# A change to a kernel

A Trainium2 kernel in Tile. Each change is traced through the code before it is run; then its result is given, and at the end why.

## The inputs

From the reference program:

~~~python
D_MODEL = 2048
BATCH = 1
SEQ = 256
DEPTH = 2
PLE_DIM = 256
N_EVEN = (DEPTH + 1) // 2
N_ODD = DEPTH // 2
DN_ALPHA = (2.0 * DEPTH) ** 0.25
DN_BETA = (8.0 * DEPTH) ** -0.25
LN_EPS = 1e-5
RMS_EPS = 1e-6
A_HEADS = 16
A_HEAD_DIM = 64
A_WIDTH = A_HEADS * A_HEAD_DIM
A_W_LORA = 96
A_A_LORA = 96
A_G_LORA = 256
A_GN_EPS = 64e-5
A_SPLITS = (A_WIDTH, A_WIDTH, A_WIDTH, A_W_LORA, A_A_LORA, A_G_LORA)
A_COLS = sum(A_SPLITS)
B_HEADS = 8
B_HEAD_DIM = 128
B_WIDTH = B_HEADS * B_HEAD_DIM
B_CONV = 4
B_CHUNK = 64
B_SPLITS = (B_WIDTH, B_WIDTH, B_WIDTH, B_WIDTH, B_HEADS, B_HEADS)
C_HEADS = 32
C_HEAD_DIM = 64
C_WIDTH = C_HEADS * C_HEAD_DIM
C_GROUPS = 4
C_STATE = 128
C_CONV = 4
C_CHUNK = 128
C_XBC = C_WIDTH + 2 * C_GROUPS * C_STATE
D_WIDTH = 2048
D_BLOCKS = 16
D_BLOCK_DIM = D_WIDTH // D_BLOCKS
D_CONV = 4
LRU_C = 8.0
D_FF = 5632
FFN_CONV = 3
EVEN_SPLITS = A_SPLITS + B_SPLITS
EVEN_IN = sum(EVEN_SPLITS)
EVEN_OUT = A_WIDTH + B_WIDTH
ODD_IN = sum(ODD_SPLITS)
~~~

The reference program's inputs, by name, type and shape:

~~~text
x: float32 [1, 256, 2048]
p: float32 [2, 1, 256, 256]
ln1_g: float32 [2, 2048]
ln1_b: float32 [2, 2048]
ln2_g: float32 [2, 2048]
ln2_b: float32 [2, 2048]
ffn_up: float32 [2, 2048, 11264]
ffn_conv_w: float32 [2, 3, 11264]
ffn_conv_b: float32 [2, 11264]
ffn_down: float32 [2, 5632, 2048]
ple_proj: float32 [2, 256, 2048]
ple_norm_g: float32 [2, 2048]
ple_gate_w: float32 [2, 2048, 2048]
ple_gate_b: float32 [2, 2048]
even_w_in: float32 [1, 2048, 7632]
even_w_out: float32 [1, 2048, 2048]
rwkv_mu: float32 [1, 3520]
rwkv_w0: float32 [1, 1024]
rwkv_w2: float32 [1, 96, 1024]
rwkv_a0: float32 [1, 1024]
rwkv_a2: float32 [1, 96, 1024]
rwkv_g2: float32 [1, 256, 1024]
rwkv_k_k: float32 [1, 1024]
rwkv_k_a: float32 [1, 1024]
rwkv_r_k: float32 [1, 16, 64]
rwkv_gn_g: float32 [1, 16, 64]
rwkv_gn_b: float32 [1, 16, 64]
gdn_conv_w: float32 [1, 4, 3072]
gdn_A_log: float32 [1, 8]
gdn_dt_bias: float32 [1, 8]
gdn_norm_g: float32 [1, 128]
odd_w_in: float32 [1, 2048, 9248]
odd_w_out: float32 [1, 4096, 2048]
mamba_conv_w: float32 [1, 4, 3072]
mamba_conv_b: float32 [1, 3072]
mamba_dt_bias: float32 [1, 32]
mamba_A_log: float32 [1, 32]
mamba_D: float32 [1, 32]
mamba_norm_g: float32 [1, 2048]
lru_conv_w: float32 [1, 4, 2048]
lru_conv_b: float32 [1, 2048]
lru_wa: float32 [1, 16, 128, 128]
lru_ba: float32 [1, 2048]
lru_wx: float32 [1, 16, 128, 128]
lru_bx: float32 [1, 2048]
lru_lambda: float32 [1, 2048]
~~~

## The kernel

This version passes the check below. Parts that the changes do not touch are left out, as marked.

~~~python
from collections import deque
from contextlib import ExitStack
import numpy as np
import concourse.bass as bass
import concourse.tile as tile
from concourse import mybir
F32 = mybir.dt.float32
F32R = mybir.dt.float32r
AF = mybir.ActivationFunctionType
ALU = mybir.AluOpType
AX = mybir.AxisListType
PSUM = bass.MemoryType.PSUM
DRAM = bass.MemoryType.DRAM
D = 2048
S = 256
NH = 0.6065306597126334
GN_EPS = 64e-5
DFF = 5632
NFF = DFF // 128
ALPHA = 4.0 ** 0.25
LN_EPS = 1e-5
RMS_EPS = 1e-6
WSHAPES = {
# ... lines 24 to 37 left out
def panels(w, blocks):
    k = w.shape[0]
    out = np.stack([w[:, b] for b in blocks])
    n, width = out.shape[0], out.shape[2]
    return np.ascontiguousarray(out.reshape(n, k // 256, 2, 128, width).transpose(0, 1, 3, 2, 4))
def halves(w, blocks):
    k = w.shape[0]
    out = np.stack([w[:, x] for b in blocks for x in (b[: len(b) // 2], b[len(b) // 2:])])
    n, width = out.shape[0], out.shape[2]
    return np.ascontiguousarray(out.reshape(n, k // 512, 2, 2, 128, width).transpose(0, 1, 4, 2, 3, 5).reshape(n, k // 512, 128, 2, 2 * width))
def span(a, n, w=512):
    return [np.arange(a + i * w, a + (i + 1) * w) for i in range(n)]
class Pack:
    def __init__(self):
        self.at, self.cols, self.n = {}, [], 0
    def add(self, name, v):
        v = np.asarray(v, np.float32)
        if v.ndim == 1:
            v = v.reshape(-1, 128).T
        assert v.shape[0] == 128
        self.at[name] = self.n
        self.cols.append(v)
        self.n += v.shape[1]
    def array(self):
        return np.ascontiguousarray(np.concatenate(self.cols, 1))
def rows128(v):
    o = np.zeros((128, 1), np.float32)
    o[: len(v), 0] = v
    return o
CW = {"reset": 256, "nstrict": 128, "incl": 128, "heads": 2}
MW = {"att": 256, "l32": 64, "u32": 64}
def where(widths, name):
    a = 0
    for k, w in widths.items():
        if k == name:
            return a, a + w
        a += w
def constants():
    p, q = np.arange(128)[:, None], np.arange(128)[None]
    reset = np.ones((128, 256), np.float32)
    reset[:, ::128] = 0
    f = {"reset": reset, "nstrict": -1.0 * (q > p), "incl": q >= p, "heads": p // 64 == np.arange(2)[None]}
    r, c = p % 64, np.arange(64)[None]
    l32 = (r // 32 == c // 32) & (r % 32 >= 16) & (c % 32 < 16)
    u32 = (r // 32 == c // 32) & (r % 32 < 16) & (c % 32 >= 16)
    m = {"att": np.concatenate([q > p, q >= p], 1), "l32": l32, "u32": u32}
    return (np.concatenate([f[k].astype(np.float32) for k in CW], 1), np.concatenate([m[k].astype(np.float32) for k in MW], 1))
# ... lines 85 to 96 left out
    al, be = 3520 + 4104, 3520 + 4096
# ... lines 98 to 143 left out
def region(ap):
    name = ap.tensor.name
    if ap.space == PSUM:
        return name, 0, 128, 0, 1
    dims = ap.ap
    if ap.space == DRAM:
        return name, 0, 1, ap.offset, ap.offset + sum(s * (n - 1) for s, n in dims) + 1
    pitch, n = dims[0]
    p, f = divmod(ap.offset, pitch)
    return name, p, p + n, f, f + sum(s * (m - 1) for s, m in dims[1:]) + 1
def overlap(a, b):
    return a[1] < b[2] and b[1] < a[2] and a[3] < b[4] and b[3] < a[4]
class Op:
    def __init__(self, x, name, a, k):
        self.x, self.name, self.a, self.k = x, name, a, k
        out = [q for q in (k.get("out", a[0] if a else None), k.get("accum_out")) if q is not None]
        self.wr = [region(q) for q in out]
        self.rd = [region(q) for q in (*a, *k.values()) if hasattr(q, "tensor") and not any(q is o for o in out)]
        self.cost = x.cost(name, a, k)
        self.take = self.give = 0
        self.tile = None
        if name == "matmul" and a[1].dtype == F32 and free(a[1]) <= 64:
            self.tile = a[1].start_partition(), a[0].start_partition()
    def names(self):
        return {q[0] for q in (*self.rd, *self.wr)}
class Engine:
    def __init__(self, m, eng, cost):
        self.m, self.eng, self.cost, self.t, self.table = m, eng, cost, 0.0, None
    def __getattr__(self, name):
        def call(*a, **k):
            op = Op(self, name, a, k)
            if self.m.rec is None:
                self.m.run(op)
            else:
                self.m.rec.append(op)
        return call
def free(ap):
    n = 1
    for x in ap.shape[1:]:
        n *= x
    return n
def pe_cost(name, a, k):
    if name == "transpose":
        return 109
    n = free(a[0])
    if a[1].dtype == F32R:
        return max(107, n / 2.4) + 2
    return max(210 if free(a[1]) > 64 else 84, n / 0.6) + 4
def dve_cost(name, a, k):
    n = max(free(x) for x in a[:2] if hasattr(x, "shape"))
    fast = name in ("tensor_copy", "tensor_scalar") and a[0].space != PSUM and a[1].space != PSUM
    ptr = sum(hasattr(x, "tensor") for x in a[2:3 if name[0] == "s" else 4]) if "scalar" in name else 0
    return 70 + n * (6 if name == "reciprocal" else 0.52 if fast else 1.04) + 60 * ptr
TABLES = {AF.Exp: {"exp"}, AF.Sigmoid: {"sigmoid"}, AF.Silu: {"silu"}, AF.Sqrt: {"sqrt"}, AF.Gelu_apprx_tanh: {"gelu"},
          AF.Tanh: {"exp", "sigmoid", "silu", "gelu"}}
def act_cost(name, a, k):
    return (50 if a[1].space == PSUM else 93) + 0.833 * free(a[0]) + 93 * sum(hasattr(k.get(x), "tensor") for x in ("scale", "bias")) + 93 * ("accum_out" in k)
def pool_cost(name, a, k):
    if name == "dma_start":
        return 1000
    if k.get("op") == ALU.pow:
        return 100 + 166 * free(a[0])
    return 100 + 0.9 * free(a[0])
def sync_cost(name, a, k):
    return 450
LAT = 190.0
class Task:
    def __init__(self, gen, prio=0.0):
        self.gen, self.prio = gen, prio
        self.ops, self.stages, self.over = deque(), 0, False
    def released(self):
        return self.over and not self.ops or self.stages > 1 or self.stages == 1 and not self.ops
class Scheduler:
    SLACK, NSIDE, NPQ = 900.0, 4, 4
    def __init__(self, nc):
        for n, c in (("tensor", pe_cost), ("vector", dve_cost), ("scalar", act_cost), ("gpsimd", pool_cost), ("sync", sync_cost)):
            setattr(self, n, Engine(self, getattr(nc, n), c))
        self.rec = None
        self.busy = set()
        self.written, self.read = {}, {}
        self.dma = 0.0
        self.posts, self.sides = [], []
        self.slots = [0.0] * self.NPQ
        self.pq = set()
# ... lines 228 to 242 left out
    def switch(self, op):
        s = TABLES.get(op.a[2]) if op.x is self.scalar and op.name == "activation" else None
        return s is not None and self.scalar.table not in s
    def run(self, op, t=None):
        x = op.x
        t = self.start(op) if t is None else t
        if self.switch(op):
            t += 1283
            self.scalar.table = min(TABLES[op.a[2]])
        if x is self.tensor:
            if op.tile is None or op.tile in self.busy:
# ... lines 254 to 266 left out
        for q in op.wr:
            for d in (self.written, self.read):
                d[q[0]] = [w for w in d.get(q[0], ()) if not (q[1] <= w[0][1] and w[0][2] <= q[2] and q[3] <= w[0][3] and w[0][4] <= q[4])]
            self.written[q[0]].append((q, end, x))
        for q in op.rd:
            l = self.read.setdefault(q[0], [])
            l[:] = [w for w in l if w[0] != q or w[2] is not x]
            l.append((q, end, x))
        if op.take:
            self.slots.sort()
# ... lines 277 to 279 left out
    def head(self, task):
        while not task.ops and not task.over:
            self.rec = []
            r = next(task.gen, "end")
# ... lines 284 to 313 left out
                    if not task.stages and n >= self.NSIDE:
                        continue
                op = self.head(task)
                if op is not None:
                    yield task, op
                elif task.over:
                    l.remove(task)
                if l is self.sides:
                    n += task.stages > 0 and not task.over
    def pick(self, now=None):
        best = None
        cand = []
        for task, op in self.tasks():
            t = self.start(op)
            if t is None or now is not None and t > (now if op.x is self.tensor else now + self.SLACK):
                continue
            cand.append((t, task, op))
        if now is None:
            u = min((c for c in cand if c[1].prio < 0), key=lambda c: c[1].prio, default=None)
            if u is not None:
                cand = [c for c in cand if c is u or c[0] + c[2].cost <= u[0]]
        for t, task, op in cand:
            key = t + task.prio + 1283 * self.switch(op)
            if best is None or key < best[0]:
                best = key, t, task, op
        return best
    def issue(self, best):
        _, t, task, op = best
        task.ops.popleft()
        self.run(op, t)
    def fill(self):
        while True:
            best = self.pick(self.tensor.t)
            if best is None:
                return
            self.issue(best)
    def need(self, cond):
        while not cond():
            best = self.pick()
            if best is None:
                assert cond(), "nothing left to issue"
                return
            self.issue(best)
class Wide:
    def __init__(self, u):
        self.u = u
    def parts(self, k):
        return self.u[k][:, 0:256], self.u[k][:, 256:512]
class Trunk(Scheduler):
    def __init__(self, ctx, tc, h, at, out, wlist):
        super().__init__(tc.nc)
        self.nc, self.h, self.at, self.out = self, h, at, out
        nc = self
        self.wlist = wlist
        self.wq = {key: i for i, key in enumerate(wlist)}
        self.n_dma = self.n_hi = self.n_lo = 0
        self.wt, self.wraw, self.names = {}, {}, {}
        self.loads = deque()
        pool = lambda name, bufs, **kw: ctx.enter_context(tc.tile_pool(name=name, bufs=bufs, **kw))
        self.cst = pool("cst", 1)
        self.wpool = pool("wp", 1)
        self.big = pool("big", self.NBIG)
        self.tmp = pool("tmp", 1)
        self.pm = pool("pm", 4, space=PSUM)
        self.pqp = pool("pq", self.NPQ, space=PSUM)
        self.dram = pool("dr", 1, space=DRAM)
        self.x1 = self.dram.tile([S, D], F32, name="x1")
        self.panel = 0
        self.done, self.used = {}, {}
        self.ident = self.cst.tile([128, 128], F32, name="ident")
        self.pk = self.cst.tile([128, h["pk"].shape[1]], F32, name="pk")
        self.cc = self.cst.tile([128, h["cst"].shape[1]], F32, name="cc")
        self.mhalf = self.cst.tile([128, 1], F32, name="mhalf")
        nc.gpsimd.memset(self.mhalf, -0.5)
        self.ones = self.cst.tile([128, 128], F32, name="ones")
        nc.gpsimd.memset(self.ones, 1.0)
    def col(self, name, j=0, n=128):
        c = self.at[name] + j
        return self.pk[:n, c:c + 1]
    def con(self, name):
        a, b = where(CW, name)
        return self.cc[:, a:b]
    def msk(self, name):
        a, b = where(MW, name)
        return self.mm[:, a:b]
    def unit(self, name, dt=F32):
        return self.big.tile([128, 512], dt, tag="u", name=name)
    def small(self, name, w):
        return self.tmp.tile([128, w], F32, tag=f"sm{w}", bufs=12, name=name)
    def psq(self, name):
        t = self.pqp.tile([128, 512], F32, tag="pq", name=name)
        self.pq.add(t.tensor.name)
        return t
    def hilo(self, hi, lo, src):
        self.scalar.copy(hi, src)
        self.vector.tensor_tensor(lo, src, hi.bitcast(F32), op=ALU.subtract)
    def mark(self, key):
        self.done[key] = self.done.get(key, 0) + 1
    def counted(self, key, gen):
        yield from gen
        yield
        self.mark(key)
    def have(self, key, n=1):
        return lambda: self.done.get(key, 0) >= n
    def until(self, key, n=1):
        while self.done.get(key, 0) < n:
            yield "wait"
    def take(self, name, n):
        while self.used.get(name, 0) >= n:
            yield "wait"
        self.used[name] = self.used.get(name, 0) + 1
    def give(self, name):
        self.used[name] -= 1
    PF, SP, NBIG, LATE = 4, 4, 73, 4
    def granule(self, between=None):
        name, p, g = self.wlist[self.n_dma]
        w = WSHAPES[name][2]
        t = self.wpool.tile([128, 2, 512], F32, tag="wr", bufs=self.PF, name="wr")
        self.follow(t, "wr", self.PF)
        if between:
            self.sync.dma_start(out=t[:, 0, :w], in_=self.h[name][p, g][:, 0])
            between()
            self.sync.dma_start(out=t[:, 1, :w], in_=self.h[name][p, g][:, 1])
        else:
            self.sync.dma_start(out=t[:, :, :w], in_=self.h[name][p, g])
        self.wraw[self.n_dma] = t
        self.n_dma += 1
        if self.n_dma > 8 and self.loads:
            self.loads.popleft()()
    def follow(self, t, tag, n):
        names = self.names.setdefault(tag, [])
        if len(names) >= n:
            end = max(w[1] for d in (self.written, self.read) for w in d.get(names[-n], ()))
            self.written[t.tensor.name] = [((t.tensor.name, 0, 128, 0, 1 << 20), end, None)]
        names.append(t.tensor.name)
    def ahead(self, j):
        n = 2 * len(self.wlist)
        while self.n_hi < min(n, j + self.SP + 2):
            i = self.n_hi // 2
            while self.n_dma < min(len(self.wlist), i + self.PF):
                self.granule()
            r = self.wraw[i][:, self.n_hi % 2, :WSHAPES[self.wlist[i][0]][2]]
            hi = self.wpool.tile([128, 512], F32R, tag="wh", bufs=self.SP + 2, name="wh")[:, :r.shape[1]]
            self.follow(hi, "wh", self.SP + 2)
            self.scalar.copy(hi, r)
            self.wt[self.n_hi] = [hi, r]
            self.n_hi += 1
        while self.n_lo < min(n, j + self.SP + 1):
            hi, r = self.wt[self.n_lo]
            lo = self.wpool.tile([128, 512], F32R, tag="wl", bufs=self.SP + 1, name="wl")[:, :r.shape[1]]
            self.follow(lo, "wl", self.SP + 1)
            self.vector.tensor_tensor(lo, r, hi.bitcast(F32), op=ALU.subtract)
            self.wt[self.n_lo][1] = lo
            self.n_lo += 1
    def weights(self, name, p, k):
        j = 2 * self.wq[name, p, k // 2] + k % 2
        self.ahead(j)
        self.wraw.pop(j // 2 - 1, None)
        return self.wt.pop(j)
    def post(self, gen, prio=0.0):
        t = Task(gen, prio)
        t.panel = self.panel
        self.posts.append(t)
    def urge(self, gen, prio=-500.0):
        t = Task(gen, prio)
        t.panel = None
        self.posts.append(t)
    def also(self, gen):
        t = Task(gen, 100.0)
        t.panel = None
        self.posts.append(t)
    def side(self, gen, prio=200.0):
        self.sides.append(Task(gen, prio))
    def next_panel(self, n):
        old = [t for t in self.posts if t.panel is not None and t.panel <= self.panel + n - 4]
        self.panel += n
        prio = [t.prio for t in old]
        for t in old:
            t.prio = min(t.prio, -2000.0)
        self.need(lambda: all(t.released() for t in old))
        for t, x in zip(old, prio):
            t.prio = min(x, 0.0)
    def bank(self, name):
        t = self.pm.tile([128, 512], F32, tag="pm", name=name)
        self.follow(t, "pm", 4)
        return t
    @staticmethod
    def kt(x, k):
        return x[k // 2][:, (k % 2) * 256:(k % 2) * 256 + 256]
    def up(self, name, p, tiles, xT, pre=None):
        ks = WSHAPES[name][1]
        nb = (len(tiles) + 1) // 2
        self.next_panel(nb)
        ps = [self.bank("pu") for _ in range(nb)]
        for k in range(2 * ks):
            if pre:
                self.need(pre(k))
            hi, lo = self.weights(name, p, k)
            mh, ml = xT.parts(k)
            for m, (c, n) in enumerate(tiles):
                o = ps[m // 2][:n, (m % 2) * 256:(m % 2) * 256 + 256]
                first = k == 0 and m % 2 == 0
                last = k == 2 * ks - 1 and (m % 2 == 1 or m == len(tiles) - 1)
                self.tensor.matmul(o, hi[:, c:c + n], mh, start=first, stop=False, skip_group_check=True)
                self.tensor.matmul(o, hi[:, c:c + n], ml, start=False, stop=False, skip_group_check=True)
                self.tensor.matmul(o, lo[:, c:c + n], mh, start=False, stop=last, skip_group_check=True)
                self.fill()
        return [ps[m // 2][:n, (m % 2) * 256:(m % 2) * 256 + 256] for m, (c, n) in enumerate(tiles)]
    def up2(self, name, p, xT):
        ks = WSHAPES[name][1]
        self.next_panel(2)
        ps = [self.bank("pu") for _ in range(2)]
        for j in range(2 * ks):
            hi, lo = self.weights(name, p, j)
            for a in range(2):
                x = xT.u[2 * j + a]
                for m in range(2):
                    c = 256 * a + 128 * m
                    k = 2 * j + a
                    self.tensor.matmul(ps[m], hi[:, c:c + 128], x, start=k == 0, stop=False, skip_group_check=True)
                    self.tensor.matmul(ps[m][:, 256:512], lo[:, c:c + 128], x[:, 0:256], start=False, stop=k == 4 * ks - 1, skip_group_check=True)
                    self.fill()
        return ps
    def whole(self, ps):
        if ps.shape[1] == 512:
            t = self.tmp.tile([128, 256], F32, tag="ph", bufs=4, name="ph")
            self.scalar.copy(t, ps[:, 256:512])
            self.vector.tensor_tensor(ps[:, 0:256], ps[:, 0:256], t, op=ALU.add)
        return ps[:, 0:256]
    def down(self, name, p, aT, g0=0, g1=None, pre=None, post=None, early=False):
        g1 = WSHAPES[name][1] if g1 is None else g1
        w = WSHAPES[name][2]
        self.next_panel(2)
        ps = [self.bank("pd") for _ in range(2)]
        def products(k, t, hi, lo):
            sh, sl = (q[:, t * 128:t * 128 + 128] for q in (aT.parts(k) if isinstance(aT, Wide) else [self.kt(q, k) for q in aT]))
            o = ps[t][:, :w]
            self.tensor.matmul(o, sh, hi, start=k == 2 * g0, stop=False)
            self.tensor.matmul(o, sh, lo, start=False, stop=False)
            self.tensor.matmul(o, sl, hi, start=False, stop=k == 2 * g1 - 1)
        n = 2 * g1 - (self.LATE if early else 0)
        for k in range(2 * g0, n):
            if pre:
                self.need(pre(k))
            hi, lo = self.weights(name, p, k)
            for t in range(2):
                products(k, t, hi, lo)
                self.fill()
        if early:
            j = 2 * self.wq[name, p, n // 2] + n % 2
            self.ahead(j)
            late = [self.wt.pop(j + i) for i in range(self.LATE)]
            for t in range(2):
                for i, (hi, lo) in enumerate(late):
                    if pre:
                        self.need(pre(n + i))
                    products(n + i, t, hi, lo)
                    if t and i < 3:
                        self.ahead(j + i + 1)
                    self.fill()
                post(t, ps[t][:, :w])
                self.fill()
        else:
            for t in range(2):
                post(t, ps[t][:, :w])
    def stats_tile(self):
        return [self.tmp.tile([128, 4, 6], F32, tag="st", bufs=4, name="st") for _ in range(2)]
    def rstd(self, var, eps, n):
        r = self.small("rstd", n)
        self.gpsimd.tensor_scalar(r, var, eps, None, op0=ALU.add)
        self.gpsimd.tensor_tensor(r, r, self.mhalf.to_broadcast([128, n]) if n > 1 else self.mhalf, op=ALU.pow)
        return r
    def ln(self, key, s, st, g, b):
        xT = self.new_W("h")
        m = [None, None]
        for t in range(2):
            self.urge(self.ln_stats(key, st, t, m), -800.0)
        for q in range(4):
            for t in range(2):
                self.urge(self.ln_rows(key, s, m, t, q))
            for k in range(4 * q, 4 * q + 4):
                if k < 2:
                    self.urge(self.ln_T1(key, s, g, b, xT, k))
                elif k % 2 == 0:
                    self.urge(self.ln_T(key, s, g, b, xT, k // 2))
        return xT, lambda k: self.have((key, "T", k))
    def ln_stats(self, key, st, t, m):
        yield from self.until((key, "sum", t), 4)
        mv = self.small("mv", 2)
        self.vector.bn_aggr(mv, st[t].rearrange("p a b -> p (a b)"))
        r = self.rstd(mv[:, 1:2], LN_EPS, 1)
        n = self.small("nmr", 1)
        if t:
            self.gpsimd.tensor_scalar(n, mv[:, 0:1], r, -1.0, op0=ALU.mult, op1=ALU.mult)
        m[t] = mv[:, 0:1], r, n
        yield
        self.mark((key, "st", t))
    def ln_rows(self, key, s, m, t, q):
        yield from self.until((key, "st", t))
        v = s[t][q]
        mu, r, n = m[t]
        if t and q:
            self.scalar.activation(v, v, AF.Identity, scale=r, bias=n)
        else:
            self.vector.tensor_scalar(v, v, mu, r, op0=ALU.subtract, op1=ALU.mult)
        yield
        self.mark((key, q))
    def transpose(self, ps, s, k):
        for t in range(2):
            self.tensor.transpose(ps[:, t * 128:t * 128 + 128], s[t][k // 4][:, (k % 4) * 128:(k % 4) * 128 + 128], self.ident)
    def transposes(self, s, i):
        ps = self.psq("xt")
        for a in range(2):
            self.transpose(ps[:, 256 * a:256 * a + 256], s, 2 * i + a)
        return ps
    def ln_T(self, key, s, g, b, xT, i):
        yield from self.until((key, i // 2), 2)
        ps = self.transposes(s, i)
        v = self.unit("lv")
        for a in range(2):
            k = 2 * i + a
            o, q = v[:, a * 256:a * 256 + 256], ps[:, a * 256:a * 256 + 256]
            hi, lo = xT.parts(k)
            if a == 0:
                self.scalar.activation(hi, q, AF.Identity, scale=self.col(g, k), bias=self.col(b, k))
                self.vector.tensor_scalar(o, q, self.col(g, k), self.col(b, k), op0=ALU.mult, op1=ALU.add)
                self.vector.tensor_tensor(lo, o, hi.bitcast(F32), op=ALU.subtract)
            else:
                self.scalar.activation(o, q, AF.Identity, scale=self.col(g, k), bias=self.col(b, k))
                self.hilo(hi, lo, o)
        yield
        for a in range(2):
            self.mark((key, "T", 2 * i + a))
            self.mark((key, "T"))
    def ln_T1(self, key, s, g, b, xT, k):
        yield from self.until((key, k // 4), 2)
        ps = self.psq("xt")[:, :256]
        self.transpose(ps, s, k)
        hi, lo = xT.parts(k)
        v = self.unit("lv")[:, :256]
        self.scalar.activation(hi, ps, AF.Identity, scale=self.col(g, k), bias=self.col(b, k))
        self.vector.tensor_scalar(v, ps, self.col(g, k), self.col(b, k), op0=ALU.mult, op1=ALU.add)
        self.vector.tensor_tensor(lo, v, hi.bitcast(F32), op=ALU.subtract)
        yield
        self.mark((key, "T", k))
        self.mark((key, "T"))
    def split(self, u, xT, i):
        for a in range(2):
            self.hilo(*xT.parts(2 * i + a), u[:, 256 * a:256 * a + 256])
        yield
    def x_T(self, s, xT, i, key):
        yield from self.until(key, 2)
        ps = self.transposes(s, i)
        for a in range(2):
            self.hilo(*xT.parts(2 * i + a), ps[:, 256 * a:256 * a + 256])
    def new_W(self, name):
        return Wide([self.unit(name, F32R) for _ in range(16)])
    def new_T(self, n, name):
        return [[self.unit(name + "h", F32R) for _ in range(n)], [self.unit(name + "l", F32R) for _ in range(n)]]
    def affine_rows(self, key, s, g, b, scale):
        yield from self.until((key, "T"), 16)
        for q in range(4):
            gb, bb = self.unit("gb"), self.unit("bb")
            self.gpsimd.dma_start(out=gb, in_=g[q * 512:q * 512 + 512].partition_broadcast(128))
            self.gpsimd.dma_start(out=bb, in_=b[q * 512:q * 512 + 512].partition_broadcast(128))
            for t in range(2):
                v = s[t][q]
                self.vector.scalar_tensor_tensor(v, v, scale, gb, op0=ALU.mult, op1=ALU.mult)
                self.vector.scalar_tensor_tensor(v, bb, scale, v, op0=ALU.mult, op1=ALU.add)
            yield
            self.mark((key, "aff", q))
    def ple_setup(self, l):
        yield from self.until(("H", 0) if l else ("Z", 0))
        e = self.ple = dict(l=l, pT=self.new_T(1, f"pT{l}"), e=[[None] * 4, [None] * 4], ss=[self.cst.tile([128, 4], F32, name=f"ss{l}{t}") for t in range(2)])
        u = self.unit("prow")
        self.gpsimd.dma_start(out=u, in_=self.h["pT"][l])
        self.hilo(e["pT"][0][0], e["pT"][1][0], u)
        yield
    def ple_panel(self, p):
        e = self.ple
        def post(t, ps):
            ev = e["e"][t][p] = self.unit("e")
            self.scalar.copy(ev, ps)
            j = self.unit("sq")
            self.scalar.activation(j, ps, AF.Square, accum_out=e["ss"][t][:, p:p + 1])
            yield
        self.down(f"pp{e['l']}", p, e["pT"], post=lambda t, ps: self.post(self.counted(("ple", e["l"], t), post(t, ps)), 1000.0))
    def ple_rows(self, t):
        e, l = self.ple, self.ple["l"]
        yield from self.until(("ple", l, t), 4)
        v = self.small("ess", 1)
        self.vector.tensor_reduce(v, e["ss"][t], axis=AX.X, op=ALU.add)
        self.vector.tensor_scalar(v, v, 1.0 / D, None, op0=ALU.mult)
        r = self.rstd(v, RMS_EPS, 1)
        for q in range(4):
            ev = e["e"][t][q]
            self.vector.scalar_tensor_tensor(ev, ev, r, e["g"][q], op0=ALU.mult, op1=ALU.mult)
            yield
            self.mark(("e", l, t, q))
    def conv(self, ps, n, taps, w, wj, bias, out):
        ps = self.whole(ps)
        last = self.col(w + str(taps - 1), wj, n)
        if bias is not None:
            self.scalar.activation(out, ps, AF.Identity, scale=last, bias=self.col(bias, wj, n))
        else:
            self.scalar.activation(out, ps, AF.Copy, scale=last)
        for j in range(taps - 2, -1, -1):
            d = taps - 1 - j
            self.vector.scalar_tensor_tensor(out[:, d:], ps[:, :256 - d], self.col(w + str(j), wj, n), out[:, d:], op0=ALU.mult, op1=ALU.add)
    def conv_post(self, ps, n, taps, w, wj, bias, out, act=None):
        self.conv(ps, n, taps, w, wj, bias, out)
        yield
        if act is not None:
            self.scalar.activation(out, out, act)
    def ffn(self, l, xT, pre):
        act = self.new_T(22, "act")
        tiles = [(128 * m, 128) for m in range(4)]
        def post(m, ps, p, gs, half):
            if half == 0:
                yield from self.conv_post(ps, 128, 3, f"fcw{l}", 4 * p + m, f"fcb{l}", self.kt(gs, m), AF.Silu)
                yield
                self.mark(("gs", l, p, m))
                return
            yield from self.take("fv", 4)
            v = self.tmp.tile([128, 256], F32, tag="fv", bufs=4, name="fv")
            self.conv(ps, 128, 3, f"fcw{l}", NFF + 4 * p + m, f"fcb{l}", v)
            yield
            yield from self.until(("gs", l, p, m))
            self.vector.tensor_tensor(v, v, self.kt(gs, m), op=ALU.mult)
            self.hilo(self.kt(act[0], 4 * p + m), self.kt(act[1], 4 * p + m), v)
            yield
            self.give("fv")
            self.mark(("act", l, (4 * p + m) // 2))
# ... lines 747 to 760 left out
    def sum_post(self, ps, t, p, s, scale, st, key, after=None):
        if after:
            yield from self.until(after)
        v = s[t][p]
        self.vector.scalar_tensor_tensor(v, v, scale, ps, op0=ALU.mult, op1=ALU.add)
        if st is not None:
            self.vector.bn_stats(st[t][:, p, :], v)
            yield
            self.mark((key, "sum", t))
    def gate_post(self, ps, l, t, p, gb, ev, s, out, parts=1):
# ... lines 771 to 787 left out
        xT, pre = self.ln(k1, s, st, f"ln1_g{l}", f"ln1_b{l}")
# ... lines 789 to 803 left out
        xT, pre = self.ln(k2, s, st, f"ln2_g{l}", f"ln2_b{l}")
# ... lines 805 to 818 left out
    def shift_post(self, ps, n, j, out, act=None):
        ps = self.whole(ps)
        self.scalar.activation(out, ps, AF.Identity, scale=self.omu[:n, j:j + 1])
        self.vector.scalar_tensor_tensor(out[:, 1:], ps[:, :255], self.col("mu", j, n), out[:, 1:], op0=ALU.mult, op1=ALU.add)
        yield
        if act is not None:
            rows, f = act
            self.scalar.activation(out[:rows], out[:rows], f)
    def even_setup(self):
        self.inv = [[self.dram.tile([8, 2, 65, 64] if j else [8, 129, 128], F32, name=f"inv{k}{j}") for j in range(3)] for k in range(self.NSIDE)]
        self.free = list(range(self.NSIDE))
        self.mm = self.cst.tile([128, self.h["msk"].shape[1]], mybir.dt.uint8, name="mm")
        self.lw = {}
    def mix_setup(self):
        self.omu = self.cst.tile([128, 28], F32, name="omu")
        self.vector.tensor_scalar(self.omu, self.pk[:, self.at["mu"]:self.at["mu"] + 28], -1.0, 1.0, op0=ALU.mult, op1=ALU.add)
        self.omka = self.cst.tile([128, 8], F32, name="omka")
        self.vector.tensor_scalar(self.omka, self.pk[:, self.at["ka"]:self.at["ka"] + 8], -1.0, 1.0, op0=ALU.mult, op1=ALU.add)
    def even_loads(self):
        put = lambda f: self.loads.append(f)
        dma = lambda out, src: put(lambda: self.sync.dma_start(out=out(), in_=src))
        dma(lambda: self.cc, self.h["cst"])
        dma(lambda: self.ident, self.h["ident"])
        put(lambda: self.mark("consts"))
        def weight(n, k, rows, q):
            w = self.lw[n, k, q] = self.unit(n)
            return w[:rows]
# ... lines 846 to 849 left out
        def mask():
            u.append(self.unit("msk"))
            return u[0][:, :self.mm.shape[1]]
        dma(mask, self.h["msk"])
        put(lambda: self.mark("msk"))
        z = self.cst.tile([128, 512], F32, name="z")
# ... lines 856 to 866 left out
    def view(x, offset, ap):
        return bass.AP(tensor=x.tensor, offset=x.offset + offset, ap=ap)
    def inverse_in(self, ab):
        while not self.free:
            yield "wait"
        k = self.free.pop(0)
        for q in range(2):
            self.nc.gpsimd.dma_start(out=self.inv[k][0][4 * q:4 * q + 4, 0:128].rearrange("u j i -> j u i"), in_=v3(ab[q], 128))
        return k
    def inverse(self, k, ab, tt):
        nc, n, inv = self.nc, len(ab), self.inv[k]
        X = self.unit("ix")
        W = self.unit("iw")
# ... lines 880 to 889 left out
        TR = W[:64, 256:512]
# ... lines 891 to 899 left out
        yield
        self.free.append(k)
        half = [slice(0, 64), slice(64, 128)]
        cu = lambda u: slice(64 * u, 64 * u + 64)
        def products(f, g):
            ps = [self.psq("iv") for _ in range(2)]
            for u in range(n):
                for b, h in enumerate(half):
                    nc.tensor.matmul(ps[b][h, cu(u)], f(u, h), g[h, cu(u)], start=True, stop=True)
            return ps
        pp = self.unit("iP")
        ps = products(lambda u, h: ab[u][h, h], ts)
# ... lines 912 to 916 left out
        def products32(rows, f, g):
            ps = [v3(self.psq("iv"), 64) for _ in range(2)]
            for u in range(n):
                for b in range(2):
                    nc.tensor.matmul(ps[b][rows[b], u, 0:32], f(u, b), g(u, b), start=True, stop=True)
            return [ps[b][rows[b], :, 0:32] for b in range(2)]
        ps = products32(up, lambda u, b: r3[up[b], u, 0:32], lambda u, b: p3[up[b], u, 0:32])
# ... lines 924 to 927 left out
        ps = products(lambda u, h: pp[h, cu(u)], tr)
# ... lines 929 to 932 left out
        ps = products32(dn, lambda u, b: ab[u][up[b], dn[b]], lambda u, b: t3[up[b], u, 0:32])
# ... lines 934 to 936 left out
        ps = products32(up, lambda u, b: p3[dn[b], u, 0:32], lambda u, b: r3[dn[b], u, 32:64])
# ... lines 938 to 941 left out
    def halves(self, out, a, b, start, stop):
        for h in (slice(0, 64), slice(64, 128)):
            self.tensor.matmul(out[h], a[:, h], b, start=start, stop=stop, skip_group_check=True)
    def solve(self, ab, tt, rhs, w, out):
        nc, n = self.nc, len(ab)
        C = n * w
        lo, hi = slice(0, 64), slice(64, 128)
        cu = lambda u: slice(w * u, w * u + w)
        ps = self.psq("s0")
# ... lines 951 to 954 left out
        ps = self.psq("s1")
        for u in range(n):
            nc.tensor.matmul(ps[hi, cu(u)], ab[u][lo, hi], out[lo, cu(u)], start=True, stop=True)
        wt = self.unit("sw")
        nc.vector.tensor_tensor(wt[hi, :C], ps[hi, :C], rhs[hi], op=ALU.add)
        yield
        ps = self.psq("s2")
        for u in range(n):
            nc.tensor.matmul(ps[hi, cu(u)], tt[u][hi], wt[hi, cu(u)], start=True, stop=True)
        nc.scalar.copy(out[hi], ps[hi, :C])
        yield
    def tok_T(self, out, srcs, eng):
        nc = self.nc
        ps = self.psq("tT")
        for t, x in enumerate(srcs):
            nc.tensor.transpose(ps[:, t * 128:t * 128 + 128], x, self.ident)
        ps = ps[:, :128 * len(srcs)]
        if eng is not None:
            (nc.scalar.copy if eng == "s" else nc.vector.tensor_copy)(out, ps)
        return ps
    def head_sums(self, ps, x):
        for c in range(2):
            for t in range(2):
                u = 4 * t + 2 * c
                self.tensor.matmul(ps[:, u:u + 2], x[:, 256 * t + 128 * c:256 * t + 128 * c + 128], self.con("heads"), start=True, stop=True)
    def rwkv(self, q, yT):
# ... lines 981 to 986 left out
        TT, STT, TS = nc.vector.tensor_tensor, nc.vector.scalar_tensor_tensor, nc.vector.tensor_scalar
# ... lines 988 to 990 left out
        KK, SQ = self.unit("KK"), self.unit("SQ")
# ... lines 992 to 994 left out
        SG, AA, GG = self.unit("SG"), self.unit("AA"), self.unit("GG")
# ... lines 996 to 1008 left out
        ps = self.psq("rT")
        nc.tensor.transpose(ps[:8, :128], r8, self.ident)
        rn = self.tmp.tile([8, 128], F32, tag="rn", bufs=2, name="rn")
        nc.scalar.copy(rn, ps[:8, :128])
        nd = self.dram.tile([8, 128], F32, name=f"nd{q}")
        nc.gpsimd.dma_start(out=nd, in_=rn)
        RN = SQ
# ... lines 1016 to 1019 left out
        ps = self.psq("lo")
# ... lines 1021 to 1025 left out
        CS = self.unit("CS")
# ... lines 1027 to 1033 left out
        E, EI = SG, self.unit("EI")
# ... lines 1035 to 1047 left out
        RKP = RN
# ... lines 1049 to 1054 left out
        AR = [self.unit("AR") for _ in range(2)]
# ... lines 1056 to 1067 left out
        AB = [self.unit("AB") for _ in range(2)]
        m4 = lambda n: n.unsqueeze(1).to_broadcast([128, 4, 128])
        strict, incl = self.msk("att")[:, 0:128], self.msk("att")[:, 128:256]
        def att(out, x, j, mask):
            ps = [self.psq("at") for _ in range(2)]
            for c in range(2):
                for t in range(2):
                    for e in range(2):
                        rows, u = slice(64 * e, 64 * e + 64), 2 * c + t
                        nc.tensor.matmul(ps[e][:, 128 * u:128 * u + 128], tl(x, t)[rows, 128 * c:128 * c + 128], tl(AR[c], t)[rows, 128 * j:128 * j + 128], start=True, stop=True)
            for e in range(2):
                nc.gpsimd.memset(out[e], 0.0)
                nc.vector.copy_predicated(v3(out[e], 128), m4(mask), v3(ps[e], 128))
# ... lines 1081 to 1083 left out
        VT, KB = self.unit("VT"), self.unit("KB")
# ... lines 1085 to 1092 left out
        of = lambda l, c: [l[4 * e + 2 * c + t] for t in range(2) for e in range(2)]
        RB = [self.unit("RB") for _ in range(2)]
# ... lines 1095 to 1099 left out
        SD = None
        for c in range(2):
            vt = VT[:, 256 * c:256 * c + 256]
            KT = [self.unit("KT") for _ in range(2)]
# ... lines 1104 to 1113 left out
            if c:
                for t in range(2):
                    nc.tensor.matmul(ps[:, 128 * t:128 * t + 128], tl(AR[c], t)[:, 0:128], SD[:, 128 * t:128 * t + 128], start=t == 0, stop=False, skip_group_check=True)
            for u in range(4):
                self.halves(ps[:, 64 * u:64 * u + 64], un(KT[u % 2], 2 * (u // 2)), vt[:, 64 * u:64 * u + 64], start=c == 0, stop=True)
            RU = self.unit("RU")
            R, UU = RU[:, 0:256], RU[:, 256:512]
# ... lines 1121 to 1123 left out
            if c == 0:
                ps = self.psq("S1")
                for t in range(2):
                    o = ps[:, 128 * t:128 * t + 128]
                    nc.tensor.matmul(o, KB[:, 128 * t:128 * t + 128], UU[:, 128 * t:128 * t + 128], start=True, stop=False)
                    nc.tensor.matmul(o, KB[:, 256 + 128 * t:384 + 128 * t], vt[:, 128 * t:128 * t + 128], start=False, stop=True)
                SD = self.unit("SD")[:, 0:256]
                nc.gpsimd.memset(SD, 0.0)
# ... lines 1132 to 1135 left out
            Y = self.psq("Y")[:, :256]
            if c:
                for t in range(2):
                    nc.tensor.matmul(Y[:, 128 * t:128 * t + 128], tl(AR[c], t)[:, 128:256], SD[:, 128 * t:128 * t + 128], start=t == 0, stop=False, skip_group_check=True)
            for u in range(4):
                o = Y[:, 64 * u:64 * u + 64]
                self.halves(o, un(RB[u % 2], 2 * c + u // 2), UU[:, 64 * u:64 * u + 64], start=c == 0, stop=False)
                self.halves(o, un(KT[u % 2], 2 * (u // 2) + 1), vt[:, 64 * u:64 * u + 64], start=False, stop=True)
            y3 = v3(Y, 64)
            b4 = lambda x: x.unsqueeze(2).to_broadcast([128, 4, 64])
# ... lines 1146 to 1166 left out
    def yu(self, yT, j, q):
        if q not in yT[j]:
            yT[j][q] = self.unit("yT", F32R)
        return yT[j][q]
    def y_out(self, yT, q, c, o):
        hi, lo = (v3(self.yu(yT, j, q), 256)[:, :, 128 * c:128 * c + 128] for j in range(2))
        self.hilo(hi, lo, v3(o, 128))
        yield
        self.mark(("y", self.layer, q))
    def gates(self):
# ... lines 1177 to 1179 left out
        TT, STT, TS = nc.vector.tensor_tensor, nc.vector.scalar_tensor_tensor, nc.vector.tensor_scalar
        L = self.A["lora"]
# ... lines 1182 to 1193 left out
        self.gd = [self.dram.tile([8, 256], F32, name=f"gd{j}") for j in range(2)]
        nc.gpsimd.dma_start(out=self.gd[0], in_=rows[:, 0:256])
        nc.gpsimd.dma_start(out=self.gd[1], in_=e)
        self.gT = self.cst.tile([128, 2, 2, 8], F32, name="gT")
        ps = self.psq("gT")
# ... lines 1199 to 1204 left out
    def softplus(self, x, e, u, d, l):
        nc = self.nc
        TT, STT, TS = nc.vector.tensor_tensor, nc.vector.scalar_tensor_tensor, nc.vector.tensor_scalar
# ... lines 1208 to 1219 left out
    def gdn_decay(self, f):
        nc = self.nc
        TT, TS = nc.vector.tensor_tensor, nc.vector.tensor_scalar
# ... lines 1223 to 1231 left out
        DA, DQ = two("DA"), two("DQ")
        for c in range(2):
            for t in range(4):
                TS(DA[c][:, 128 * t:128 * t + 128], self.kt(gcb, t)[:, 128 * c:128 * c + 128], self.gT[:, 1, c, 4 * f + t:4 * f + t + 1], 0.0, op0=ALU.subtract, op1=ALU.min)
            nc.scalar.activation(DA[c], DA[c], AF.Exp)
            egc, kdl = self.small("egc", 4), self.small("kdl", 4)
# ... lines 1238 to 1247 left out
    def gdn(self, f, yT):
        nc, A = self.nc, self.A
        TT, STT, TS = nc.vector.tensor_tensor, nc.vector.scalar_tensor_tensor, nc.vector.tensor_scalar
# ... lines 1251 to 1255 left out
        RQ = [two("RQ"), two("RK")]
        rn = self.unit("rn")
        nd = self.dram.tile([4, 512], F32, name=f"nq{f}")
# ... lines 1259 to 1279 left out
        KQ = [two("KQ") for _ in range(2)]
# ... lines 1281 to 1287 left out
        AB, QT = two("AB"), two("QT")
# ... lines 1289 to 1299 left out
        VB = two("VB")
# ... lines 1301 to 1305 left out
        KD = self.unit("KD")
        ps = self.tok_T(None, [self.kt(k, t)[:, 0:128] for t in range(4)], None)
        TT(v3(KD, 128), v3(ps, 128), b4(kdl), op=ALU.mult)
# ... lines 1309 to 1311 left out
        ST = None
        for c in range(2):
            R = VB[c]
# ... lines 1315 to 1322 left out
            UU = self.unit("UU")
            yield from self.solve(ab[4 * c:4 * c + 4], tt[4 * c:4 * c + 4], R, 128, UU)
            if c == 0:
# ... lines 1326 to 1328 left out
                ST = self.unit("ST")
                nc.scalar.copy(ST, ps)
                yield
            O = self.psq("O")
# ... lines 1333 to 1357 left out
    def act_post(self, ps, out, fn):
        ps = self.whole(ps)
        self.nc.scalar.activation(out, ps, fn)
        yield
    def rows_in(self, src):
        s = [[self.unit("x") for _ in range(4)] for t in range(2)]
        for q in range(4):
            for t in range(2):
                self.gpsimd.dma_start(out=s[t][q], in_=src[t * 128:t * 128 + 128, q * 512:q * 512 + 512])
        return s
    def even(self):
        self.layer = 0
        xT = self.new_W("x0")
# ... lines 1371 to 1377 left out
        for i, u in enumerate(us):
            self.urge(self.counted(("x0", i), self.split(u, xT, i)))
            if i == 0:
                self.need(self.have(("x0", 0)))
                self.ahead(0)
        self.even_setup()
        A = self.A = {}
# ... lines 1385 to 1392 left out
        ps = self.up("lora", 0, lt, xT, lambda k: self.have(("x0", k // 2)))
# ... lines 1394 to 1417 left out
    def odd_setup(self):
        w = [self.small("lam", 16) for _ in range(5)]
        a = self.at["lam"]
        self.vector.tensor_scalar(w[0], self.pk[:, a:a + 16], -1.0, None, op0=ALU.mult)
        self.softplus(*w)
        self.ls = self.cst.tile([128, 32], F32, name="ls")
        self.vector.tensor_scalar(self.ls[:, 0:16], w[0], -8.0, None, op0=ALU.mult)
        self.vector.tensor_scalar(self.ls[:, 16:32], w[0], 8.0, None, op0=ALU.mult)
        yield
    def z_post(self, ps, t, p, Z):
        nc = self.nc
        if p == 0:
            nc.vector.tensor_tensor(self.dt[:, 32 * t:32 * t + 32], ps[:, 0:32], self.m32[:, 32:64], op=ALU.add)
        z = 416 * p - 32
        a = max(z, 0)
        while a < z + 416:
            b = min(z + 416, (a // 512 + 1) * 512)
            nc.scalar.activation(Z[t][a // 512][:, a % 512:a % 512 + b - a], ps[:, a - z:b - z], AF.Silu)
            a = b
        yield
    def steps(self):
        nc = self.nc
        TT, TS = nc.vector.tensor_tensor, nc.vector.tensor_scalar
# ... lines 1441 to 1449 left out
        ps = self.psq("ac")
        nc.tensor.matmul(ps[:, 0:64], self.con("incl"), la, start=True, stop=True)
        nc.tensor.matmul(ps[:, 64:96], self.ones, la[:, 0:32], start=True, stop=True)
        self.ac = self.cst.tile([128, 64], F32, name="ac")
        self.eac = self.cst.tile([128, 32], F32, name="eac")
        self.dec = self.cst.tile([128, 32], F32, name="dec")
# ... lines 1456 to 1465 left out
        self.acd = self.dram.tile([32, 256], F32, name="acd")
# ... lines 1467 to 1469 left out
    def ssd(self, g, Z, yT):
        nc, A = self.nc, self.A
        TT, STT, TS = nc.vector.tensor_tensor, nc.vector.scalar_tensor_tensor, nc.vector.tensor_scalar
# ... lines 1473 to 1485 left out
        ps = self.psq("cb")
# ... lines 1487 to 1493 left out
        S = None
        for c in range(2):
# ... lines 1496 to 1501 left out
            W = [self.unit("W") for _ in range(2)]
            for j in range(8):
                TS(un(W[j // 4], j % 4), un(self.kt(acb, j), c), self.ac[:, 32 * c + 8 * g + j:32 * c + 8 * g + j + 1], 0.0, op0=ALU.subtract, op1=ALU.min)
                if j % 4 == 3:
                    nc.scalar.activation(W[j // 4], W[j // 4], AF.Exp)
# ... lines 1507 to 1509 left out
            if c == 0:
# ... lines 1511 to 1515 left out
                S = self.unit("S")
# ... lines 1517 to 1524 left out
            Y = self.psq("Y")
# ... lines 1526 to 1545 left out
    def lru(self, j):
        nc, A = self.nc, self.A
        TT, STT = nc.vector.tensor_tensor, nc.vector.scalar_tensor_tensor
        yield from self.until(("xb", j), 4)
        yield from self.until("ls")
        X = A["xb", j]
# ... lines 1552 to 1555 left out
        R, I = ([self.unit(n) for _ in range(2)] for n in "RI")
# ... lines 1557 to 1564 left out
        H = A["H", j] = [self.unit("H") for _ in range(2)]
# ... lines 1566 to 1585 left out
    def gelu_post(self, ps, j, m, yT):
        v = self.kt(self.A["yb", j], m)
        self.scalar.activation(v, self.whole(ps), AF.Gelu_apprx_tanh)
        yield
        yield from self.until(("H", j))
        self.vector.tensor_tensor(v, v, self.kt(self.A["H", j], m), op=ALU.mult)
        q = 8 + 2 * j + m // 2
        cs = slice(256 * (m % 2), 256 * (m % 2) + 256)
        self.hilo(self.yu(yT, 0, q)[:, cs], self.yu(yT, 1, q)[:, cs], v)
        yield
        self.mark(("y", 1, q))
    def odd(self, xT):
        self.layer = 1
        A = self.A = {}
        yT = [{}, {}]
        Z = [[self.unit("Z") for _ in range(4)] for _ in range(2)]
        self.dt = self.cst.tile([128, 64], F32, name="dt")
        self.m32 = self.cst.tile([128, 96], F32, name="m32")
# ... lines 1604 to 1637 left out
    def out_proj(self, name, yT, s, parts):
        st = self.stats_tile()
        for n, (a, b) in enumerate(parts):
            last = n == len(parts) - 1
            for p in range(4):
                self.down(name, p, yT, a, b, lambda k: self.have(("y", self.layer, k // 2), 2), early=last and p == 3,
                          post=lambda t, ps, n=n, p=p, last=last: self.post(self.sum_post(ps, t, p, s, 1.0 if n else ALPHA, st if last else None, ("ln1", self.layer)), -1000.0 if last and p == 3 else 0.0))
        return s, st
def v3(ap, n):
    return ap.rearrange("p (a b) -> p a b", b=n)
def order0():
    w = [("lora", 0, g) for g in range(8)]
    w += [(n, 2 * p + s, g) for n, p in PANELS0 for s in range(2) for g in range(4)]
    w += [("out0", p, g) for a, b in PARTS0 for p in range(4) for g in range(a, b)]
    return w
def order1():
    w = [("zdt", p, g) for p in range(5) for g in range(8)]
    w += [("xbc", p, g) for p in range(12) for g in range(4)]
    w += [("inD", p, g) for p in range(16) for g in range(4)]
    w += [("out1", p, g) for a, b in PARTS1 for p in range(4) for g in range(a, b)]
    return w
def order_tail(l):
    w = [(f"pp{l}", p, 0) for p in (0, 1)]
    w += [(f"ua{l}", 0, g) for g in range(8)]
    w += [(f"up{l}", p, g) for p in range(42) for g in range(4)]
    w += [(f"dn{l}", p, g) for p in range(4) for g in range(22)]
    w += [(f"pp{l}", p, 0) for p in (2, 3)]
    w += [(f"gw{l}", p, g) for p in range(4) for g in range(8)]
    return w
_SHAPE = (1, S, D)
def trunk(tc, h, at, out):
    with ExitStack() as ctx, tc.manual_schedule():
        t = Trunk(ctx, tc, h, at, out, order0() + order_tail(0) + order1() + order_tail(1))
        xT = t.layer_tail(0, *t.even(), False)
        t.layer_tail(1, *t.odd(xT), True)
        t.need(lambda: not t.posts)
def kernel(**inputs):
    import concourse.bacc as bacc
    from concourse.bass_utils import run_bass_kernel_spmd
    arrays, at = layout(inputs)
    nc = bacc.Bacc("TRN2", target_bir_lowering=False, num_devices=1)
    h = {n: nc.dram_tensor(f"in_{n}", a.shape, mybir.dt.from_np(a.dtype), kind="ExternalInput").ap() for n, a in arrays.items()}
    out = nc.dram_tensor("out_0", (S, D), F32, kind="ExternalOutput").ap()
    with tile.TileContext(nc) as tc:
        trunk(tc, h, at, out)
    r = run_bass_kernel_spmd(nc, [{f"in_{n}": a for n, a in arrays.items()}], core_ids=[0])
    return np.asarray(r.results[0]["out_0"]).reshape(_SHAPE)
~~~

## The check

Each version is built for the chip and then run in the instruction-level simulator with its race detector on. The run must end, and the outputs must be finite and agree with the reference within bounds. A version can fail by a data race, a semaphore race, a deadlock, NaN or inf, wrong values, a read of memory that it has not written, or a refusal by the build. The simulator fills memory that was never written with NaN and refuses most reads of bytes that still belong to an earlier tile. Tile gives a tile its slot at its first write; tiles of one tag take their slots in the order in which the code first writes them, while other ready work may be reordered; a deadlock over slots is found when the kernel is built.

## Change 1, to the kernel above

~~~diff
--- before.py
+++ after.py
@@ -523,16 +523,22 @@
         ks = WSHAPES[name][1]
         self.next_panel(2)
         ps = [self.bank("pu") for _ in range(2)]
-        for j in range(2 * ks):
-            hi, lo = self.weights(name, p, j)
-            for a in range(2):
-                x = xT.u[2 * j + a]
-                for m in range(2):
-                    c = 256 * a + 128 * m
-                    k = 2 * j + a
-                    self.tensor.matmul(ps[m], hi[:, c:c + 128], x, start=k == 0, stop=False, skip_group_check=True)
-                    self.tensor.matmul(ps[m][:, 256:512], lo[:, c:c + 128], x[:, 0:256], start=False, stop=k == 4 * ks - 1, skip_group_check=True)
-                    self.fill()
+        for g in range(ks):
+            w = [self.weights(name, p, 2 * g), self.wt.pop(2 * self.wq[name, p, g] + 1)]
+            for i in range(2):
+                for a in range(2):
+                    k = 4 * g + 2 * i + a
+                    for m in range(2):
+                        c = 256 * a + 128 * m
+                        self.tensor.matmul(ps[m], w[i][0][:, c:c + 128], xT.u[k], start=k == 0, stop=False, skip_group_check=True)
+                        self.fill()
+            for i in range(2):
+                for a in range(2):
+                    k = 4 * g + 2 * i + a
+                    for m in range(2):
+                        c = 256 * a + 128 * m
+                        self.tensor.matmul(ps[m][:, 256:512], w[i][1][:, c:c + 128], xT.u[k][:, 0:256], start=False, stop=k == 4 * ks - 1, skip_group_check=True)
+                        self.fill()
         return ps
     def whole(self, ps):
         if ps.shape[1] == 512:
~~~

### Trace

1. The diff, hunk by hunk.
   - There is one hunk, in `up2`. The loop `for j in range(2 * ks)` becomes `for g in range(ks)`, one trip per granule.
   - Two weight pairs are fetched per trip: `self.weights(name, p, 2 * g)` and a direct `self.wt.pop(2 * self.wq[name, p, g] + 1)`. Touched: dictionaries `wt` and `wraw`, tags "wr" (4 slots), "wh" (6) and "wl" (5).
   - All eight hi matmuls of a granule come first (whole bank `ps[m]`, moving `xT.u[k]`), then all eight lo matmuls (columns 256:512, moving `xT.u[k][:, 0:256]`). Touched: two "pm" banks.
   - `self.fill()` now follows each matmul, 16 calls per granule where there were 8.
   - `next_panel(2)`, the two `bank` calls and `return ps` stay.

2. Do the new indices name the same data?
   - The old `k` was `2 * j + a`. With j = 2g+i this is 4g+2i+a, the new expression.
   - With 2048 rows, `halves` gives k // 512 = 4 granules, so ks = 4. Trip g=0 covers k = 0..3, g=2 covers 8..11, g=3 covers 12..15. `new_W` makes 16 units, so 15 is in bounds.
   - The stationary slice `c = 256 * a + 128 * m` takes 0, 128, 256, 384, each 128 wide, inside the 512-column granule half.
   - `w[i]` is element J+i, where J = 2·wq. `weights(name, p, 2 * g)` computes `2 * self.wq[name, p, k // 2] + k % 2` = 2·wq[name,p,g]. The direct pop takes that plus 1. Both agree with the old j = 2g and 2g+1.

3. Is `wt[J+1]` present, with its lo already made, when it is popped without its own `ahead`?
   - `ahead(J)` runs `while self.n_hi < min(n, j + self.SP + 2)`, so hi tiles exist up to J+5.
   - It then runs `while self.n_lo < min(n, j + self.SP + 1)`, so lo tiles exist up to J+4.
   - `self.wt[self.n_lo][1] = lo` has therefore replaced the raw slice for J+1. At the very end of the list the limit is n, and J+1 ≤ n-1, so the cap does not hide it.
   - The pair is [hi, lo], both F32R, as the matmuls need. No raw F32 operand reaches them.

4. Are the "wh" slots enough when two elements are held at once?
   - At the next trip, `ahead(J+2)` is called with n_hi = J+6. It makes hi J+6 and J+7. With 6 slots these take the slots of J and J+1.
   - Every hi matmul on `w[0][0]` and `w[1][0]` has already been issued in trip g. The lo subtractions that read hi J and J+1 also came before, since n_lo was J+5.
   - In numbers, for J=100: hi 100..105 live; matmuls on 100 and 101; then hi 106 over 100 and 107 over 101. For these slots the new writes wait on work ahead of them on PE and Vector, so the slots form no cycle.

5. The "wl" slots, five of them.
   - For J=100, lo 100..104 live. `ahead(102)` makes lo 105 and 106, over the slots of 100 and 101.
   - Their last readers are the second loop nest of trip g, including i=1, a=1, m=1, all issued before `weights` is called again.
   - `ahead` is never called between the two loop nests: only `fill` is, and the printed posted generators do not call `weights`. Holding both lo tiles to the end of the granule is safe.

6. Raw granules, tag "wr", four slots: does going from one `ahead` per element to one per pair let a DMA take a slot too early?
   - Entering `ahead(100)` in steady state, n_hi = 104 and n_lo = 103. The hi loop has i = 52 and calls `granule` until n_dma = 56, so granule 55 takes the slot of granule 51, which holds elements 102 and 103.
   - Lo 103 has not been issued yet; it follows in the lo loop and reads granule 51 through its `r`.
   - In the old order, `ahead(99)` made hi 104 with granule 55 and only then lo 103: the same pending reader.
   - Does the pair form a cycle? The DMA for 55 must await the Vector read of 51. That read needs hi 103 (made earlier) and the "wl" slot of 98, whose matmuls are already issued. Scalar copies 104 and 105 read granule 52, not 55, and take "wh" slots 98 and 99, also finished with in program order. Nothing on Scalar, Vector or PE ahead of lo 103 waits for granule 55, so the wait ends.

7. Does `self.wraw.pop(j // 2 - 1, None)` run often enough, now that only even j call it? For either parity, j//2 is the granule number, so the single call removes the same entry. `ahead` looks up only `wraw[n_hi // 2]`, for J=100 number 52, while the pop removes 49. No missing key arises.

8. Boundaries with other panels.
   - After the last trip n_hi = J+6 and n_lo = J+5, one less than the old code left. The next panel begins with an even k and calls `ahead(J+2)`, which makes two of each, so `up` and `down` start with the tiles they expect.
   - Coming from an early `down`, n_hi can be ahead: with first late element j, its last `ahead(j + 3)` leaves n_hi = j+9. The next J = j+4 raises it to J+6 = j+10. The four late elements had all their t=1 products issued before this. Nothing is skipped.

9. PSUM accumulation.
   - For k=0, each `ps[m]` gets `start=True` over all 512 columns. Per the Trainium skill's PSUM page, `first_mm` clears the bits of the whole bank on the written quadrants and then sets those written. The columns 256:512 are thus set by the first matmul.
   - All later matmuls in that bank, hi k=1..15 and every lo, carry `start=False` and accumulate. No lo precedes the k=0 hi: that would need the second nest first.
   - m=0 and m=1 lie in separate banks, so the start for m=1 does not clear m=0.
   - The stop flag falls on lo k=15 for each m, the last write of each bank. The skill says `last_mm` has no observable effect.
   - The sum contains the same 32 terms per bank in another order; the fp32 rounding change is tiny.

10. Can a reader see the bank before the late lo matmuls? The posts receive `ps` only after `up2` returns, and `whole` reads `ps[:, 256:512]` and `ps[:, 0:256]` in ops issued after them. The data dependency covers both halves.

11. The extra `fill` calls.
    - `fill` picks candidates at the current tensor time. Its ops belong to tasks with their own banks ("pq") or to earlier panels' "pm" banks; `next_panel` has made old readers issue before a bank is reused. A foreign matmul between two of this group's matmuls goes to another bank and does not clear these bits.
    - The modelled matmul costs are unchanged in sum, so side work shifts only slightly. Could the shift exhaust the 73 "u" slots? Much of `start`, `run` and `tasks` is left out, and the lifetimes of units cannot be totalled. The printed hunk allocates no unit and delays no release of one beyond a granule's matmuls: `xT.u[k]` is read in the second nest, but belongs to the layer's long-lived input. This remains the residual risk.

12. Weighing. The riskiest new access is the direct `self.wt.pop(... + 1)` with both lo tiles kept through the second nest. It is closed by `while self.n_lo < min(n, j + self.SP + 1)`, which makes lo up to J+4, and by the absence of any `ahead` until both nests are issued. Indices, slots, start flags and raw granules all hold. Only a schedule-dependent slot shortage stays open, and nothing printed points to it. The forecast is that the version passes.

Verdict before the run: it passes the check (chance of passing: 91 in 100).

### Result

The version passed the check. It also gave the right result on a Trainium2 chip.

## Why change 1 passed

A near version deadlocked:

~~~text
DeadlockException: Deadlock detected!
Tile wr_666 (needed by I-667, InstDMACopy from kernel.py::279) is waiting for a slot of tag 'wr' (without tag= or offset=, a tile's tag is its name) of pool 'wp' (bufs=4); all of that tag's slots are held by wr_536, wr_565, wr_600, wr_635.
If the tiles on a line above must be live at the same time, raise bufs= for their tag or give some of them another tag.
  line 1688, in kernel: with tile.TileContext(nc) as tc:
~~~

From that version to this one:

~~~diff
--- before.py
+++ after.py
@@ -447,5 +447,5 @@
             self.written[t.tensor.name] = [((t.tensor.name, 0, 128, 0, 1 << 20), end, None)]
         names.append(t.tensor.name)
-    def ahead(self, j, held=0):
+    def ahead(self, j):
         n = 2 * len(self.wlist)
         while self.n_hi < min(n, j + self.SP + 2):
@@ -459,5 +459,5 @@
             self.wt[self.n_hi] = [hi, r]
             self.n_hi += 1
-        while self.n_lo < min(n, j + self.SP + 1 - held):
+        while self.n_lo < min(n, j + self.SP + 1):
             hi, r = self.wt[self.n_lo]
             lo = self.wpool.tile([128, 512], F32R, tag="wl", bufs=self.SP + 1, name="wl")[:, :r.shape[1]]
@@ -466,7 +466,7 @@
             self.wt[self.n_lo][1] = lo
             self.n_lo += 1
-    def weights(self, name, p, k, held=0):
+    def weights(self, name, p, k):
         j = 2 * self.wq[name, p, k // 2] + k % 2
-        self.ahead(j, held)
+        self.ahead(j)
         self.wraw.pop(j // 2 - 1, None)
         return self.wt.pop(j)
@@ -525,7 +525,6 @@
         ps = [self.bank("pu") for _ in range(2)]
         for g in range(ks):
-            w = []
+            w = [self.weights(name, p, 2 * g), self.wt.pop(2 * self.wq[name, p, g] + 1)]
             for i in range(2):
-                w.append(self.weights(name, p, 2 * g + i, i))
                 for a in range(2):
                     k = 4 * g + 2 * i + a
~~~

The place most easily broken is the gap between refilling a "wr" slot and issuing the last read of the granule that held it. For `ahead(100)`, hi 104 makes `granule()` issue granule 55, which takes the slot of granule 51. Lo 103 still has to read granule 51. The lo loop follows in the same call through `while self.n_lo < min(n, j + self.SP + 1)`, with no `fill` or `need` between. Lo 103 takes the slot of lo 98, whose matmuls are already issued.

The near version calls `weights` with `held=i`. In its trip for 98 and 99, `ahead(99, 1)` issues hi 104 and granule 55, but its lo limit is 99 + 5 - 1 = 103, so lo 103 is not made. It comes only in `ahead(100)`, after the trip's remaining matmuls and their `fill` calls. The message says that wr_666 waits while wr_536, wr_565, wr_600 and wr_635 hold all four slots, which fits this postponed reader.

The message does not name the rest of the cycle. Likely a filled op ahead of lo 103 needs a load, and that load sits on the sync queue behind the blocked granule, where `self.loads.popleft()()` puts it. The deciding rule, from code and message: a slot's last reader must not stand behind work that waits on the refill.

The trace in hindsight. The forecast was right, and step 6 covers the place that the near version broke, although step 12 named the direct pop and the held lo tiles as the riskiest access. It found granule 55 over granule 51 with lo 103 pending, and closed it by the lo loop in the same `ahead` and the freed lo 98 slot. It did not mention the loads that `granule` can queue behind the refill; they cause no cycle here because no side work is issued between the two loops. Steps 3 to 5 and 8 recount correctly: hi to J+5, lo to J+4, six and five slots, and j+9 then j+10 after an early `down`. Step 11 rested on left-out scheduler lines; the pass settles its doubt about "u" slots for this build. The chip gave the right result too.

To carry over. When a change moves or postpones a prefetch call in a manually ordered kernel, check for each refilled slot that the old tile's last reader is issued before any side work that could wait on the refill or on transfers queued behind it.
